# A change to a kernel

A Trainium2 kernel in Tile. Each change is traced through the code before it is run; then its result is given, and at the end why.

## The inputs

From the reference program:

~~~python
D_MODEL = 1024
BATCH = 1
SEQ = 512
DEPTH = 2
GRID_W = 64
CTX_LEN = 256
MIX_W = D_MODEL
DA_HEAD_DIM = 64
DA_W = MIX_W // 2
DA_HEADS = DA_W // (2 * DA_HEAD_DIM)
FN_W = MIX_W - DA_W
FN_GROUPS = 4
FN_GW = FN_W // FN_GROUPS
Q_BLOCK = 128
ROPE_THETA = 10000.0
ROPE_AXIS_DIM = DA_HEAD_DIM // 2
HY_FILTER_EMB = 33
HY_FILTER_HIDDEN = 64
HY_DECAY_TARGET = 1e-2
HY_FAST_DECAY = 0.3
HY_SLOW_DECAY = 1.5
FFN_HIDDEN = ((8 * D_MODEL // 3 + 127) // 128) * 128
N_MOD = 6
LN_EPS = 1e-5
F32 = jnp.float32
kernel_name = 'hybrid_diffattn_fnet_hyena_convffn_dit'
~~~

The reference program's inputs, by name, type and shape:

~~~text
x: float32 [1, 512, 1024]
c: float32 [1, 1024]
ctx: float32 [1, 256, 1024]
c_ctx: float32 [1024]
mod_w: float32 [2, 1024, 6144]
mod_b: float32 [2, 6144]
ln1_g: float32 [2, 1024]
ln1_b: float32 [2, 1024]
ln2_g: float32 [2, 1024]
ln2_b: float32 [2, 1024]
ffn_w_in: float32 [2, 1024, 5632]
ffn_conv_w: float32 [2, 3, 5632]
ffn_conv_b: float32 [2, 5632]
ffn_w_out: float32 [2, 2816, 1024]
da_w_in: float32 [1, 1024, 2048]
da_w_out: float32 [1, 1024, 1024]
da_lam_q1: float32 [1, 64]
da_lam_k1: float32 [1, 64]
da_lam_q2: float32 [1, 64]
da_lam_k2: float32 [1, 64]
da_subln_g: float32 [1, 128]
hy_w_in: float32 [1, 1024, 3072]
hy_conv_w: float32 [1, 3, 3072]
hy_conv_b: float32 [1, 3072]
hy_f_w1: float32 [1, 33, 64]
hy_f_b1: float32 [1, 64]
hy_f_w2: float32 [1, 64, 64]
hy_f_b2: float32 [1, 64]
hy_f_w3: float32 [1, 64, 64]
hy_f_b3: float32 [1, 64]
hy_f_freq: float32 [1, 64]
hy_f_w4: float32 [1, 64, 2048]
hy_d: float32 [1, 1024]
hy_w_out: float32 [1, 1024, 1024]
~~~

## The kernel

This version passes the check below. Parts that the changes do not touch are left out, as marked.

~~~python
import math
from contextlib import ExitStack, contextmanager
import numpy as np
import concourse.bass as bass
import concourse.tile as tile
from concourse import mybir
from concourse.masks import make_identity
F32 = mybir.dt.float32
F32R = mybir.dt.float32r
AF = mybir.ActivationFunctionType
ALU = mybir.AluOpType
AX = mybir.AxisListType
PSUM = bass.MemoryType.PSUM
DRAM = bass.MemoryType.DRAM
D = 1024
L = 512
LC = 256
KD = D // 128
FH = 2816
NF = FH // 128
NH = 4
EPS = 1e-5
ALPHA = 4.0**0.25
LAM0 = 0.2
POST = 0.8
TWO_PI = 2.0 * math.pi
MAGIC = 12582912.0
# ... lines 28 to 30 left out
def r12(a):
    u = np.ascontiguousarray(a, np.float32).view(np.uint32)
    u = (u + np.uint32(0x7FF) + ((u >> np.uint32(12)) & np.uint32(1))) & np.uint32(0xFFFFF000)
    return u.view(np.float32)
def parts(a):
    a = np.asarray(a, np.float64)
    hi = r12(a.astype(np.float32))
    lo = r12((a - hi.astype(np.float64)).astype(np.float32))
    return np.stack([hi, lo])
# ... lines 40 to 93 left out
def layouts(I):
    A = {}
# ... lines 96 to 138 left out
    return A
MODB0, FCV0, HCV0, HD0, SG0 = 0, 96, 96 + 16 * NF, 192 + 16 * NF, 200 + 16 * NF
class Trunk:
    WB = 4
    NS = 6
    EARLY = 2
    slot = 0
    ATT = "SFLV.SFLVM.VSFLM.SFLVM.SFLVM.SFLVM.SFLVM.SFLVM.SFLVM.LVMS.SFFLVM.SFLVMF.SLVM.SFLVM.SFLVM.SVFLM"
    HY = "GPGSIPSPISPGISGxI"
    def __init__(self, tc, I, out, dbg=None):
        self.tc, self.nc, self.I, self.out, self.dbg = tc, tc.nc, I, out, dbg or {}
    def dump(self, name, ap):
        if name in self.dbg:
            self.nc.sync.dma_start(self.dbg[name], ap)
    def pool(self, name, bufs=1, **kw):
        return self.tc.tile_pool(name=name, bufs=bufs, reuse_waits="tile", **kw)
    def bank(self, tag, bufs, name, n=1):
        shape = [128, 512] if n == 1 else [128, n, 512]
        return self.ps.tile(shape, F32, tag=tag, bufs=bufs, name=name)
    def big(self, name, slot=None):
        if slot is None:
            slot = self.slot % 4
            self.slot += 1
        return self.bank(f"big{slot}", 1, name, 2)
    def h_tiles(self, name):
        return tuple(
            Halves([self.H.tile([128, 4, L], F32R, tag=f"h{x}{i}", name=f"{name}{x}{i}") for i in range(2)])
            for x in "hl"
        )
    def raw(self, src, name):
        t = self.W.tile([128, 2048], F32, tag="raw", bufs=3, name=name)
        self.nc.sync.dma_start(t if len(src.shape) == 2 else t.rearrange("p (k d) -> p k d", k=2), src)
        return t
    def constant(self, pool, src, shape, name, **kw):
        ts = []
        for i in range(2):
            t = pool.tile(shape, F32R, name=f"{name}{i}", **kw)
            self.nc.gpsimd.dma_start(t, src[i])
            ts.append(t)
        return ts
    def sub(self, lo, src, hi, eng="dve"):
        e = self.nc.vector if eng == "dve" else self.nc.gpsimd
        return e.tensor_tensor(lo, src, hi.bitcast(F32), op=ALU.subtract)
    def split(self, hi, lo, src, eng="dve"):
        return self.nc.scalar.copy(hi, src), self.sub(lo, src, hi, eng)
    @contextmanager
    def behind(self, on=True):
        with ExitStack() as es:
            for ins in self.fence if on else ():
                es.enter_context(self.tc.issue_after(ins.ins))
            yield
    def wtile(self, tag, shape, name):
        n = self.turn.get(tag, 0)
        self.turn[tag] = n + 1
        n %= sum(b for _, b in self.rings)
        for pool, bufs in self.rings:
            if n < bufs:
                return pool.tile(shape, F32R, tag=tag, bufs=bufs, name=name)
            n -= bufs
    def wsplit(self, raw, name, take=(None, None)):
        hs, ls = [], []
        for i in range(2):
            h, l = ((take[i] or self.wtile)(f"w{x}", [128, 1024], f"{name}{x}{i}") for x in "hl")
            self.split(h, l, raw[:, i * 1024 : (i + 1) * 1024])
            hs.append(h)
            ls.append(l)
        return hs, ls
    def mm3(self, ps, lh, ll, rh, rl, first=True, last=True):
        mm = self.nc.tensor.matmul
        mm(ps, ll, rh, start=first, stop=False, skip_group_check=True)
        mm(ps, lh, rl, start=False, stop=False, skip_group_check=True)
        mm(ps, lh, rh, start=False, stop=last, skip_group_check=True)
    def proj(self, outs, w):
        hs, ls = w
        for k in range(KD):
            for ps, col, th, tl, cols in outs:
                o = (k % 4) * 256 + col * 128
                self.mm3(
                    ps, hs[k // 4][:, o : o + 128], ls[k // 4][:, o : o + 128], th[:, k, cols], tl[:, k, cols],
                    k == 0, k == KD - 1,
                )
    def tiny(self, tag, n):
        t = self.sm.tile([128, n], F32, tag=tag, bufs=2, name=tag)
        return [t[:, i : i + 1] for i in range(n)]
    def rstd(self, r, var, eps, scale=1.0):
        nc = self.nc
        nc.scalar.activation(r, var, AF.Sqrt, bias=eps, scale=scale)
        nc.vector.reciprocal(r, r)
    def mod_jobs(self, l, piece):
        nc = self.nc
        acc = self.cst.tile([128, D], F32, tag="acc", name=f"acc{l}{piece}")
        nc.gpsimd.memset(acc, 0.0)
        nc.sync.dma_start(acc[0:1], self.I["modb"][l : l + 1, piece * D : (piece + 1) * D])
        for k in range(0, KD, 2):
            w = self.raw(self.I["modw"][l, piece, k : k + 2].rearrange("k p d -> p k d"), f"mw{l}{piece}{k}")
            for i in range(2):
                c = self.cT[:, k + i, 0:1]
                nc.vector.scalar_tensor_tensor(acc, w[:, i * D : (i + 1) * D], c, acc, op0=ALU.mult, op1=ALU.add)
            yield
        for _ in range(2):
            yield
        if piece in (2, 5):
            g = self.cst.tile([128, D], F32, tag="gate", name=f"g{l}{piece}")
            for h in range(2):
                ps = self.spare(f"pmr{h}")
                hs = slice(h * 512, (h + 1) * 512)
                nc.tensor.matmul(ps, self.ones[:, 0:1].broadcast_to((128, 128)), acc[:, hs], start=True, stop=True)
                nc.scalar.copy(g[:, hs], ps)
            self.mods[l, piece, 0] = g
        else:
            ps = self.spare("pmf")
            for m in range(KD):
                nc.tensor.matmul(
                    ps[:, 2 * m : 2 * m + 2], acc[:, m * 128 : (m + 1) * 128], self.ones[:, 0:2], start=True,
                    stop=True, skip_group_check=True,
                )
            m = self.mod_tile(l, piece, 0)
            nc.vector.tensor_scalar(m, ps[:, 0:16:2], 1.0 if piece in (1, 4) else 0.0, None, op0=ALU.add)
            self.mods[l, piece, 0] = m
        yield
    def mod_queue(self, pieces):
        for l, piece in pieces:
            yield from self.mod_jobs(l, piece)
    def mod_step(self, n=1):
        for _ in range(n):
            next(self.modq, None)
    def mod(self, l, piece):
        while (l, piece, 0) not in self.mods:
            next(self.modq)
        return self.mods[l, piece, 0]
    def mod_tile(self, l, piece, s):
        return self.cst.tile([128, KD], F32, tag=f"mod{piece}{s}", name=f"mod{l}{piece}{s}")
    def ln_rows(self, l, which, scale):
        rows = []
        for i in range(2):
            t = self.rows.tile([128, D], F32, tag=f"row{i}", name=f"ln{l}{which}{i}")
            self.nc.sync.dma_start(t, self.I["ln"][l, 2 * which + i : 2 * which + i + 1].broadcast_to((128, D)))
            if scale != 1.0:
                self.nc.gpsimd.tensor_scalar(t, t, scale, 0.0, op0=ALU.mult, op1=ALU.add)
            rows.append(t)
        return rows
    def run(self):
        nc, tc, I = self.nc, self.tc, self.I
        with ExitStack() as es:
            enter = es.enter_context
            self.cst = enter(tc.tile_pool(name="cst", bufs=1))
            self.sm = enter(tc.tile_pool(name="sm", bufs=1))
            self.W = enter(tc.tile_pool(name="W", bufs=1))
            self.rings, self.turn = [(self.W, self.WB)], {}
            self.H = enter(tc.tile_pool(name="H", bufs=1))
            self.dr = enter(tc.tile_pool(name="dr", bufs=1, space=DRAM))
            self.mods = {}
            self.modq = self.mod_queue([(0, 4), (0, 3)])
            hp = enter_pool(self.pool("hc", side="right"))
            ch = hp.pool.tile([128, KD, LC], F32R, name="ch")
            cl = hp.pool.tile([128, KD, LC], F32R, name="cl")
            mp = enter_pool(self.pool("mT"))
            mT = Cols(mp.pool, [4, 5, 6, 7, 0, 1, 2, 3], "mT")
            with tc.tile_pool(name="ps0", bufs=1, space=PSUM) as self.ps:
                with self.pool("start") as sp:
                    th, tl = self.start(sp)
            with self.pool("ps1", space=PSUM) as self.ps:
                self.spare = lambda name: self.bank("pj", 2, name)
                with self.pool("att") as self.p:
                    fp, rest = self.attention(th, tl, ch, cl, mT, hp)
                fp.close()
# ... lines 305 to 307 left out
            xd = [self.dr.tile([4, 128, D], F32, name=f"xd{i}") for i in range(3)]
# ... lines 309 to 311 left out
            self.spare = lambda name: self.big(name)[:, 0]
            with self.pool("s1") as self.sp, self.pool("tmp1") as self.tmp, self.pool("rows1") as self.rows:
                th, tl = self.h_tiles("f0")
                self.mixed(0, rest, xs, th, tl)
            mp.close()
            self.modq = self.mod_queue([(0, 5), (1, 1), (1, 0), (1, 4)])
            xp.close()
            fp = enter_pool(self.pool("filt", side="right"))
            with self.pool("hid0") as hp, self.pool("u0") as self.tmp:
                hid = self.ffn_in(0, hp, th, tl, self.filters(fp.pool, hp))
                fp.close()
# ... lines 323 to 327 left out
            xp.close()
            self.modq = self.mod_queue([(1, 2), (1, 3)])
            vp = enter_pool(self.pool("yx"))
            y = Cols(vp.pool, range(KD), "yx")
            with self.pool("hy") as p:
                pp, rest = self.hyena(p, th, tl, y, pp)
            pp.close()
# ... lines 335 to 338 left out
            self.spare = lambda name: self.big(name)[:, 0]
            with self.pool("tmp2") as self.tmp, self.pool("s2") as self.sp, self.pool("rows2") as self.rows:
                th, tl = self.h_tiles("f1")
                self.mixed(1, rest, xs, th, tl)
            vp.close()
            self.modq = self.mod_queue([(1, 5)])
            xp.close()
            with self.pool("hid1") as hp, self.pool("u1") as self.tmp:
                hid = self.ffn_in(1, hp, th, tl, iter(()))
                xp = enter_pool(self.pool("X3", side="right"))
# ... lines 349 to 353 left out
    def start(self, p):
        nc, I = self.nc, self.I
        c16 = self.sm.tile([16, 128], F32, name="c16")
        nc.scalar.dma_start(c16, I["cc"])
        self.pp = self.cst.tile([128, I["pp"].shape[1]], F32, name="pp")
        xn, mw = {}, {}
        def load_mods(piece, k):
            n = (1 - piece) * 4 + k // 2
            if n < 3:
                w = self.W.tile([128, 2, D], F32, tag="raw", bufs=3, name=f"mw0{piece}{k}")
            else:
                w = p.tile([128, 2, D], F32, tag=f"mw{n}", name=f"mw0{piece}{k}")
            nc.sync.dma_start(w, I["modw"][0, piece, k : k + 2].rearrange("k p d -> p k d"))
            for i in range(2):
                mw[piece, k + i] = w[:, i]
        def load_x(i):
            xn[i] = p.tile([128, 2, D], F32, tag=f"xn{i}", name=f"xin{i}")
            nc.sync.dma_start(xn[i], I["x"][256 * (i - 1) : 256 * i].rearrange("(t p) d -> p t d", p=128))
# ... lines 372 to 376 left out
        self.ident = self.cst.tile([128, 128], F32, name="ident")
        make_identity(nc, self.ident)
        self.ones = self.cst.tile([128, 2], F32, name="ones")
        nc.vector.memset(self.ones, 1.0)
        self.eps = self.cst.tile([128, 2], F32, name="eps")
# ... lines 382 to 384 left out
        ps = self.bank("po", 1, "pc")
        nc.tensor.transpose(ps[:, 0:16], c16, self.ident[0:16, 0:16])
        self.cT = self.cst.tile([128, KD, 2], F32, name="cT")
        nc.vector.tensor_copy(self.cT, ps[:, 0:16].rearrange("p (s k) -> p k s", s=2))
        def norm(i):
            for t in range(2):
                self.plain_norm(xn[i][:, t], f"{i}{t}")
        def mods(piece):
            ps = self.bank("pm", 2, f"pm{piece}", 2)
            m2 = self.cst.tile([128, 2, 512], F32, tag=("gate", "acc")[piece], name=f"m2{piece}")[0:2]
            for c in range(0, KD, 2):
                for h in range(2):
                    for k in (c, c + 1):
                        w = mw[piece, k][:, h * 512 : (h + 1) * 512]
                        nc.tensor.matmul(ps[0:2, h], self.cT[:, k], w, start=(k == 0), stop=(k == KD - 1))
                yield
            nc.scalar.copy(m2[:, 0], ps[0:2, 0])
            nc.vector.tensor_copy(m2[:, 1], ps[0:2, 1])
            pt = self.bank("po", 1, f"pmt{piece}")
            o = MODB0 + piece * 8
            ms = [self.mod_tile(0, piece, i) for i in range(2)]
            for h in range(2):
                for m in range(4):
                    x = 4 * h + m
                    nc.tensor.transpose(
                        pt[:, 2 * x : 2 * x + 2], m2[:, h, m * 128 : (m + 1) * 128], self.ident[0:2, 0:2]
                    )
            for i in range(2):
                nc.vector.tensor_tensor(ms[i], pt[:, i:16:2], self.pp[:, o : o + 8], op=ALU.add)
                if piece == 1:
                    nc.vector.tensor_scalar(ms[i], ms[i], 1.0, None, op0=ALU.add)
                self.mods[0, piece, i] = ms[i]
            yield
        def step(g, n):
            for _ in range(n):
                next(g, None)
        th, tl = self.h_tiles("m0")
        up = {}
        def lift(k):
            up[k] = self.bank("sc", 3, "pt")
            for t in range(4):
                nc.tensor.transpose(
                    up[k][:, t * 128 : (t + 1) * 128], xn[1 + t // 2][:, t % 2, k * 128 : (k + 1) * 128], self.ident
                )
        def fill(k):
            sc, sh = (self.mods[0, x, 0][:, k : k + 1] for x in (1, 0))
            f = p.tile([128, L], F32, tag="f1", bufs=2, name=f"f1{k}")
            if k % 2:
                nc.vector.tensor_scalar(f, up[k], sc, sh, op0=ALU.mult, op1=ALU.add)
            else:
                nc.scalar.activation(f, up[k], AF.Identity, scale=sc, bias=sh)
            self.split(th[:, k, :], tl[:, k, :], f)
        ms, mb = mods(1), mods(0)
        step(ms, 1)
        for _ in self.filter_head(p):
# ... lines 440 to 454 left out
    def plain_norm(self, x, name):
        nc = self.nc
        st = self.sm.tile([128, 2, 8], F32, tag=f"st{name[-1]}", bufs=2, name="st" + name)
        for s in range(2):
            nc.vector.bn_stats(st[:, s, 0:6], x[:, s * 512 : (s + 1) * 512])
        mu, var, r = (st[:, 0, 6:7], st[:, 0, 7:8], st[:, 1, 6:7])
        nc.vector.bn_aggr(st[:, 0, 6:8], st[:, :, 0:6])
        self.rstd(r, var, self.eps[:, 0:1])
        nc.vector.tensor_scalar(x, x, mu, r, op0=ALU.subtract, op1=ALU.mult)
    def gate_rows(self):
        nc = self.nc
        acc = self.cst.tile([128, D], F32, tag="acc", name="acc02")
        nc.sync.dma_start(acc[1:2], self.I["modb"][0:1, 2 * D : 3 * D])
        ps = self.first_blk
# ... lines 469 to 477 left out
        g = self.cst.tile([128, D], F32, tag="gate", name="g02")
# ... lines 479 to 484 left out
    def context(self, xc, ch, cl):
        for half in range(2):
            pt = self.bank("blk", 2, "blk", 3).rearrange("p a b -> p (a b)")
            for k in range(4):
                for t in range(2):
                    o = k * LC + t * 128
                    c = (4 * half + k) * 128
                    self.nc.tensor.transpose(pt[:, o : o + 128], xc[t][:, c : c + 128], self.ident)
            for k in range(4):
                kk = 4 * half + k
                sc, sh = (self.mods[0, x, 1][:, kk : kk + 1] for x in (1, 0))
                f = self.p.tile([128, LC], F32, tag="e0", bufs=2, name="fc")
                self.nc.scalar.activation(f, pt[:, k * LC : (k + 1) * LC], AF.Identity, scale=sc, bias=sh)
                self.split(ch[:, kk, :], cl[:, kk, :], f)
    def sine(self, p, ps, i, out):
        nc = self.nc
        ab = p.tile([128, 2, 256], F32, tag="ev", bufs=2, name=f"sa{i}")
        a, b = ab[:, 0], ab[:, 1]
        nc.vector.tensor_scalar(a, ps, self.fb[:, i : i + 1], self.fb[:, 3:4], op0=ALU.add, op1=ALU.mult)
        nc.vector.tensor_scalar(b, a, 1.0 / TWO_PI, MAGIC, op0=ALU.mult, op1=ALU.add)
        nc.vector.tensor_scalar(b, b, -MAGIC, None, op0=ALU.add)
        for c in (C1, C2, C3):
            nc.vector.scalar_tensor_tensor(a, b, -c, a, op0=ALU.mult, op1=ALU.add)
        nc.vector.tensor_scalar(a, a, 3.1415925, -3.1415925, op0=ALU.min, op1=ALU.max)
        nc.scalar.activation(out, a, AF.Sin)
    def filter_head(self, p):
        nc, I = self.nc, self.I
        z = p.tile([66, 256], F32, tag="h", bufs=4, name="z")
        nc.scalar.dma_start(z, I["k_z"])
        fw = p.tile([128, 3, 128], F32, tag="h", bufs=4, name="fw")
        nc.scalar.dma_start(fw, I["fw"])
        fb = p.tile([128, 4], F32, name="fb")
        nc.scalar.dma_start(fb, I["fb"])
        self.fb = fb
        yield
        cur = z
        for i in range(3):
            ps = self.bank("po", 1, "pz")[:, 0:256]
            nc.tensor.matmul(ps, fw[0:66, 0] if i == 0 else fw[:, i], cur, start=True, stop=True)
            nx = p.tile([128, 256], F32, tag="h", bufs=4, name=f"hd{i}")
            self.sine(p, ps, i, nx)
            cur = nx
        hi = p.tile([128, 256], F32R, tag="h", bufs=4, name="hdh")
        nc.scalar.copy(hi, cur)
        self.sub(cur, cur, hi)
        self.hst = self.cst.tile([128, 2, 256], F32R, name="hst")
        for i in range(2):
            half = slice(i * 64, (i + 1) * 64)
            nc.scalar.copy(self.hst[0:64, i], hi[half].bitcast(F32))
            nc.vector.tensor_copy(self.hst[64:128, i], cur[half])
        yield
    def filters(self, p, hp):
        nc, I = self.nc, self.I
# ... lines 538 to 542 left out
        self.kd = self.dr.tile([4, 4, 128, 2, 256], F32, name="kd")
        self.rn = self.cst.tile([128, KD, 2], F32, name="rn")
        fw4 = I["fw4"].rearrange("p (b c) -> p b c", b=2)
        yield
        for qt in range(4):
            cs = slice(qt * 256, (qt + 1) * 256)
            dec = p.tile([128, 4, 1, 256], F32, tag="dec", name=f"dec{qt}")
            nc.sync.dma_start(dec, I["k_decay"][qt])
            raw = p.tile([128, 2, 256], F32, tag="h", bufs=3, name=f"w4r{qt}")
            for i in range(2):
                nc.sync.dma_start(raw[i * 64 : (i + 1) * 64], fw4[:, :, cs])
            w4 = p.tile([128, 2, 256], F32, tag="h", bufs=3, name=f"w4{qt}")
            nc.vector.tensor_tensor(w4[:, 0], raw[:, 0], raw[:, 1], op=ALU.add)
            nc.vector.tensor_tensor(w4[:, 1], raw[:, 0], raw[:, 1], op=ALU.subtract)
            w4h, w4l = (p.tile([128, 2, 256], F32R, tag=f"w4{x}", name=f"w4{x}{qt}") for x in "hl")
            self.split(w4h, w4l, w4)
            hh, hl = (p.tile([128, 4, 2, 256], F32R, tag=f"h{x}", name=f"h{x}{qt}") for x in "hl")
            nacc = p.tile([128, 256], F32, tag="nacc", name=f"nacc{qt}")
            for half in range(2):
# ... lines 562 to 567 left out
                for e in range(2):
                    tt = 2 * half + e
                    h = p.tile([128, 2, 256], F32, tag="h", bufs=3, name=f"h{qt}{tt}")
# ... lines 571 to 581 left out
                    else:
                        nc.vector.tensor_tensor(h[:, 0], h[:, 0], h[:, 1], op=ALU.max)
                        nc.gpsimd.tensor_tensor(nacc, nacc, h[:, 0], op=ALU.add)
                yield
            for s, (q, o) in enumerate(((0, 3), (2, 1))):
                k2 = [p.tile([128, 2, 256], F32, tag=f"k2{i}", name=f"k2{qt}{s}{i}") for i in range(2)]
# ... lines 588 to 597 left out
                for r in range(2):
                    ps = pk[:, r].rearrange("p (e c) -> p e c", e=2)
                    ev = p.tile([128, 256], F32, tag="ev", name="ev")
# ... lines 601 to 606 left out
                if s == 0:
                    yield
            ps = self.spare("pn")
            for j in range(2):
# ... lines 611 to 616 left out
            nc.vector.tensor_scalar(rs[:, :, 1], rs[:, :, 0], -1.0, None, op0=ALU.mult)
            yield
    def attention(self, th, tl, ch, cl, mT, hp):
        nc, I, p = self.nc, self.I, self.p
        rope = p.tile([128, 2, L], F32, name="rope")
        nc.scalar.dma_start(rope, I["k_rope"])
        lam = p.tile([128, 4, 64], F32, tag="kf", name="lam")
        nc.scalar.dma_start(lam, I["lam"].broadcast_to((128, 256)))
        nc.vector.tensor_tensor(lam[:, 0:2], lam[:, 0:2], lam[:, 2:4], op=ALU.mult)
        ls = self.sm.tile([128, 2], F32, name="ls")
        nc.vector.tensor_reduce(ls, lam[:, 0:2], axis=AX.X, op=ALU.add)
        nc.scalar.activation(ls, ls, AF.Exp)
        nlam = self.sm.tile([128, 1], F32, name="nlam")
        nc.vector.tensor_tensor(nlam, ls[:, 1:2], ls[:, 0:1], op=ALU.subtract)
        nc.vector.tensor_scalar(nlam, nlam, -LAM0, None, op0=ALU.add)
        gp = self.sm.tile([128, 1], F32, name="gp")
# ... lines 633 to 637 left out
        self.ql = [p.tile([128, L], F32R, name=f"ql{s}") for s in range(2)]
# ... lines 639 to 641 left out
        for i, _ in enumerate(self.project_qk(0, *src, between=lambda: self.context(xc, ch, cl))):
            if i == 0:
                for t in range(2):
                    xc.append(p.tile([128, D], F32, tag=f"pt{t}", name=f"xc{t}"))
# ... lines 646 to 648 left out
        for _ in self.project_tokens(0, 0, src):
            pass
        def fillers():
            yield from self.project_qk(1, *src)
            yield from self.project_qk(2, *src)
            yield from self.project_tokens(0, 1, src)
            yield from self.project_qk(3, *src)
            hp.close()
            self.fp = enter_pool(self.pool("fc", side="right"))
            fs = self.constant(self.fp.pool, I["k_fseq"], [128, 4, L], "fs")
            ft = p.tile([128, 2, 2, 128], F32R, tag="rsw", name="fc")
# ... lines 660 to 662 left out
            for g in range(2):
                yield from self.project_tokens(1, g, src[2:])
            for g in range(2):
                yield from self.fourier(g, self.v[1, g], fs, fc, mT)
        fill = fillers()
        last, later = None, None
        for b, ops in enumerate(self.ATT.split(".")):
            h, t = divmod(b, 4)
            cur = None
            for op in ops:
                if op == "S":
                    if t == 0:
                        Q, K = self.split_qk(h)
                    cur = (h, t, *self.softmax(h, t, Q, K))
                elif op == "F":
                    next(fill, None)
                elif op == "L" and later:
                    self.scale_heads(*later, mT)
# ... lines 681 to 683 left out
                elif op == "M":
                    self.mod_step(1)
            last = cur
        if later:
            self.scale_heads(*later, mT)
        next(fill, None)
        later = self.values(*last, mT)
        for _ in fill:
# ... lines 692 to 695 left out
    def roped(self, ps, out, name):
        nc = self.nc
        s = self.p.tile([128, L], F32, tag="rsw", name=name)
        nc.vector.stream_shuffle(s, ps, [(i + 16) % 32 for i in range(32)])
        nc.vector.tensor_tensor(out, ps, self.rope[:, 0], op=ALU.mult)
        nc.vector.tensor_tensor(s, s, self.rope[:, 1], op=ALU.mult)
        nc.vector.tensor_tensor(out, out, s, op=ALU.add)
    def project_qk(self, h, ch, cl, th, tl, between=None):
# ... lines 704 to 706 left out
        ps = self.bank("pj", 2, "pq")
        self.proj([(ps, 0, th, tl, al)], w)
        q = p.tile([128, L], F32, tag="qr", name=f"qr{h}")
        self.roped(ps, q, f"q{h}")
        yield
        kf = p.tile([128, LC + L], F32, tag="kf", name=f"kf{h}")
        ps = self.bank("pj", 2, "pk")
# ... lines 714 to 717 left out
        ps = self.bank("pj", 2, "pkc")
        self.proj([(ps[:, cx], 1, ch, cl, cx)], w)
        nc.scalar.copy(kf[:, 0:LC], ps[:, cx])
        self.qk[h] = q, kf
        yield
    def project_tokens(self, which, pair, srcs):
        p = self.p
# ... lines 725 to 729 left out
        else:
            oh, ol = (p.tile([128, n, 256], F32R, tag=f"v{x}", bufs=2, name=name + x) for x in "hl")
        self.v[which, pair] = oh, ol
        for i in range(0, n, 2):
# ... lines 734 to 743 left out
            self.split(oh[:, i : i + 2], ol[:, i : i + 2], ps)
            yield
    def split_qk(self, h):
        nc, p = self.nc, self.p
        qr, kf = self.qk[h]
        Q, K = [], []
        for s in range(2):
            a, b = slice(64 * s, 64 * s + 64), slice(64 - 64 * s, 128 - 64 * s)
            qh = p.tile([128, L], F32R, tag=f"qh{s}", name=f"qh{h}{s}")
# ... lines 753 to 756 left out
            ks = p.tile([128, LC + L], F32R, tag=f"ks{s}", name=f"ks{h}{s}")
# ... lines 758 to 761 left out
        self.sums = self.sm.tile([128, 4], F32, tag="sums", bufs=2, name=f"sums{h}")
        return Q, K
    def softmax(self, h, t, Q, K):
        nc, p = self.nc, self.p
        LK = LC + L
# ... lines 767 to 776 left out
        ps = [blk[:, s * LK : (s + 1) * LK] for s in range(2)]
        for s in range(2):
            nc.vector.tensor_reduce(nm[s], ps[s], axis=AX.X, op=ALU.max, negate=True)
        for s in range(2):
            e.append(p.tile([128, LK], F32, tag=f"e{s}", bufs=2 - s, name=f"e{s}"))
# ... lines 782 to 786 left out
    def values(self, h, t, blk, e, sums, mT):
        nc, p = self.nc, self.p
        NK = (LC + L) // 128
        if t % 2 == 0:
            self.pt = [p.tile([128, NK, 256], F32R, tag=f"pt{i}", name=f"pt{h}{t}{i}") for i in range(2)]
        pth, ptl = self.pt
        for k in range(NK):
            ks = slice(k * 128, (k + 1) * 128)
            nc.tensor.transpose(blk[:, ks], e[:, ks], self.ident)
        os = slice((t % 2) * 128, (t % 2 + 1) * 128)
        self.split(pth[:, :, os], ptl[:, :, os], blk[:, 0 : NK * 128].rearrange("p (k q) -> p k q", k=NK))
# ... lines 798 to 806 left out
        if t == 1:
            self.sq = p.tile([128, L], F32, tag="sq", name=f"sq{h}")
# ... lines 809 to 812 left out
        ps = self.bank("pj", 2, "prs")
# ... lines 814 to 824 left out
    def scale_heads(self, h, sums, mT):
        nc = self.nc
        pr = self.bank("pj", 2, "pr")
        for t in range(4):
            nc.tensor.matmul(
                pr[:, t * 128 : (t + 1) * 128], sums[:, t : t + 1].broadcast_to((128, 128)), self.ident, start=True,
                stop=True, skip_group_check=True,
            )
        nc.vector.scalar_tensor_tensor(mT[:, h], pr, self.gp, mT[:, h], op0=ALU.mult, op1=ALU.mult)
    def fourier(self, pair, fx, fs, fc, mT):
        nc = self.nc
        ax = {}
        for g in range(2):
# ... lines 838 to 842 left out
            self.split(ax[g][:, 0], ax[g][:, 1], pa)
        yield
        for g in range(2):
            f = mT[:, NH + 2 * pair + g]
# ... lines 847 to 853 left out
            nc.vector.tensor_tensor(f[:, 1:256], f[:, 1:256], pi[:, 1:256], op=ALU.subtract)
        yield
    def ahead(self, srcs, name, th, tl):
        ws = [self.wsplit(self.raw(src, f"{name}{j}"), f"{name}{j}") for j, src in enumerate(srcs)]
        yield
        self.begun = [self.big("pf", 1 + j) for j in range(len(srcs))]
        for c, cols in enumerate((slice(0, 256), slice(256, 512))):
            for j, (w, ps) in enumerate(zip(ws, self.begun)):
                for i in range(2):
                    self.proj([(ps[:, i, cols], i, th, tl, cols)], w)
                if j == c == 0:
                    yield
        yield
    def out_stage(self, l, which, src, wsrc, order, pre, head, spill=None):
        nc = self.nc
# ... lines 869 to 871 left out
        def prepare(i, shared, spare):
# ... lines 873 to 883 left out
            elif spill:
                sh = self.sp.tile([128, L], F32R, tag="sh", bufs=self.NS, name="sh")
                sl = spill() if i else self.cst.tile([128, L], F32R, tag="acc", name="sl")
# ... lines 887 to 889 left out
            else:
                sh, sl = (self.sp.tile([128, L], F32R, tag=f"s{x}", bufs=3, name=f"s{x}") for x in "hl")
# ... lines 892 to 896 left out
        def rest(xs, th, tl, tail, shared, spare, nxt):
# ... lines 898 to 900 left out
            def accumulate(t, k):
                sh, sl, wh, wl = ops[k]
                ts = slice(t * 128, (t + 1) * 128)
                for i, (a, b) in enumerate(((sl, wh), (sh, wl), (sh, wh))):
                    for h in range(2):
                        nc.tensor.matmul(
                            py[t][:, h], a[:, ts], b[:, h * 512 : (h + 1) * 512], start=(k == 0 and i == 0),
                            stop=(k == n - 1 and i == 2), skip_group_check=True,
                        )
            def finish(t):
                self.norm_tile(l, which, t, py[t], xs[t], junk, lng, lnb, th, tl)
                xs.done(t)
                if nxt and t >= 2:
                    next(nxt)
            for i in range(n):
                if i >= len(pre):
# ... lines 917 to 921 left out
                if which:
                    self.mod_step(1)
            if nxt:
                next(nxt)
            junk = self.cst.tile([128, 2, 512], F32, tag="acc", name=f"junk{l}{which}")
            for t in range(4):
                for i in range(n - tail, n):
                    accumulate(t, i)
                if t:
                    finish(t - 1)
            finish(3)
        return rest
    def norm_tile(self, l, which, t, py, x, junk, lng, lnb, th, tl):
        nc = self.nc
        final = th is None
        e = self.eps[:, 0:1] if final else self.eps[:, 1:2]
        name = f"{l}{which}{t}"
        y = self.tmp.tile([128, D], F32, tag="tmp0", bufs=2, name="y" + name)
        s1, m1, v1, r1, s2, m2, v2, r2 = self.tiny(f"sv{t % 2}{t // 2}", 8)
        xh, yh = (a.rearrange("p (a b) -> p a b", a=2) for a in (x, y))
        al = 1.0 if l or which else ALPHA
        nc.vector.scalar_tensor_tensor(yh, xh, al, py, op0=ALU.mult, op1=ALU.add, accum_out=s1)
        nc.vector.tensor_scalar(m1, s1, -1.0 / D, None, op0=ALU.mult)
        nc.scalar.activation(junk, yh, AF.Square, bias=m1, accum_out=v1)
        self.rstd(r1, v1, self.eps[:, 0:1], 1.0 / D)
        nc.vector.scalar_tensor_tensor(x, y, m1, lng, op0=ALU.add, op1=ALU.mult)
        nc.vector.scalar_tensor_tensor(
            x, x, r1, lnb, op0=ALU.mult, op1=ALU.add, **({} if final else {"accum_out": s2})
        )
        if final:
            nc.sync.dma_start(self.out[0, t * 128 : (t + 1) * 128], x)
            return
        nl, sc, sh = (l, 4, 3) if which == 0 else (l + 1, 1, 0)
        sc, sh = self.mod(nl, sc), self.mod(nl, sh)
        nc.vector.tensor_scalar(m2, s2, -1.0 / D, None, op0=ALU.mult)
        nc.scalar.activation(y, x, AF.Square, bias=m2, accum_out=v2)
        self.rstd(r2, v2, e, 1.0 / D)
        nc.vector.tensor_tensor(m2, m2, r2, op=ALU.mult)
        nc.scalar.activation(y, x, AF.Identity, scale=r2, bias=m2)
        pt = self.big("pt", 0)
        for k in range(KD):
            nc.tensor.transpose(
                pt[:, k // 4, (k % 4) * 128 : (k % 4 + 1) * 128], y[:, k * 128 : (k + 1) * 128], self.ident
            )
        ts = slice(t * 128, (t + 1) * 128)
        f = self.tmp.tile([128, KD, 128], F32, tag="tmp1", bufs=1 if which == 0 else 2, name="f" + name)
        for k in range(KD):
            ps = pt[:, k // 4, (k % 4) * 128 : (k % 4 + 1) * 128]
            a, b = sc[:, k : k + 1], sh[:, k : k + 1]
            if k % 2:
                nc.vector.tensor_scalar(f[:, k], ps, a, b, op0=ALU.mult, op1=ALU.add)
            else:
                nc.scalar.activation(f[:, k], ps, AF.Identity, scale=a, bias=b)
        for a in (slice(0, 4), slice(4, 8)):
            self.fence = self.split(th[:, a, ts], tl[:, a, ts], f[:, a])
    def mixed(self, l, rest, xs, th, tl):
        with self.pool(f"W3{l}") as pool:
            spare = lambda tag, shape, name, dt=F32R: pool.tile(shape, dt, tag="w3", bufs=10, name=name)
            g = self.ahead([self.I["ffi"][l, j] for j in range(self.EARLY)], f"wi{l}", th, tl)
            rest(xs, th, tl, 6, 5, spare, g)
    def conv(self, ps, col, out):
        nc = self.nc
        w = self.pp[:, col : col + 4]
        nc.scalar.activation(out, ps, AF.Identity, scale=w[:, 1:2], bias=w[:, 3:4])
        nc.vector.scalar_tensor_tensor(out[:, 1:], ps[:, : L - 1], w[:, 0:1], out[:, 1:], op0=ALU.mult, op1=ALU.add)
        nc.vector.scalar_tensor_tensor(
            out[:, : L - 1], ps[:, 1:], w[:, 2:3], out[:, : L - 1], op0=ALU.mult, op1=ALU.add
        )
    def ffn_in(self, l, hp, th, tl, side):
        nc, I = self.nc, self.I
        hid = []
        self.scratch = lambda shape, name, dt=F32: hp.tile(shape, dt, tag="hid", bufs=NF // 2, name=name)
        next(side, None)
        for j in range(NF):
            if j < self.EARLY:
                ps = self.begun[j]
            else:
                with self.behind(j < self.EARLY + 2):
                    w = self.wsplit(self.raw(I["ffi"][l, j], f"wi{l}{j}"), f"wi{l}{j}")
                ps = self.big("pf")
                for i in range(2):
                    self.proj([(ps[:, i], i, th, tl, slice(0, L))], w)
            for _ in range(2 if j >= self.EARLY else 0):
                next(side, None)
            u = self.tmp.tile([128, 2, L], F32, tag=f"tmp{j % 2}", bufs=2, name="u")
            for i in range(2):
                self.conv(ps[:, i], FCV0 + (l * 2 * NF + i * NF + j) * 4, u[:, i])
            nc.scalar.activation(u[:, 0], u[:, 0], AF.Gelu)
            if j % 2 == 0:
                hid.append(self.scratch([128, 2, L], f"hid{l}{j // 2}"))
            nc.vector.tensor_tensor(hid[j // 2][:, j % 2], u[:, 0], u[:, 1], op=ALU.mult)
            if l or j < 11:
                self.mod_step(1 if j >= 3 or l == 0 else 0)
            else:
                self.mod_step(1 + j % 2)
        for _ in side:
            pass
        self.mod_step(40)
        return hid
    def ffn_out(self, l, hp, hid, xs, nxt, extra=None):
        I = self.I
        n = [0]
        def spare(tag, shape, name, dt=F32R):
            n[0] += 1
            if extra and n[0] <= 2:
                return extra.tile(shape, dt, tag="w4", bufs=2, name=name)
            return hp.tile(shape, dt, tag="hid", bufs=NF // 2, name=name)
        more = 1 if extra else 0
        with self.pool(f"s{l}") as self.sp, self.pool(f"rowsf{l}") as self.rows:
            src = lambda k: hid[k // 2][:, k % 2]
            th, tl, g = None, None, None
            if nxt:
                th, tl = self.h_tiles(nxt)
                g = self.ahead([I["hyxv"][j] for j in range(2)], "wv", th, tl)
            self.out_stage(l, 1, src, I["ffo"][l], range(NF), [], 1)(xs, th, tl, 5 + more, 4 + more, spare, g)
        return th, tl
    def hyena(self, p, th, tl, y, pp):
        nc, I = self.nc, self.I
        fw = self.constant(p, I["k_fwd"], [128, 2048], "fw")
        iv = self.constant(p, I["k_inv"], [128, 8, 256], "iv")
        al = slice(0, L)
        def project(qt):
            v = p.tile([128, 2, L], F32, tag="v", bufs=2, name=f"v{qt}")
            pmh = p.tile([128, 4, 256], F32R, tag="pmh", name=f"pmh{qt}")
            pml = p.tile([128, 4, 256], F32R, tag="pml", name=f"pml{qt}")
            for jj in range(2):
                j = 2 * qt + jj
                if qt:
                    w = self.wsplit(self.raw(I["hyxv"][j], f"wv{j}"), f"wv{j}")
                    ps = [self.bank("px", 4, "px") for _ in range(2)]
                else:
                    ps = [self.begun[j][:, i] for i in range(2)]
                u = p.tile([128, L], F32, tag="u", bufs=2, name="u")
                for i in range(2):
                    if qt:
                        self.proj([(ps[i], i, th, tl, al)], w)
                    self.conv(ps[i], HCV0 + (8 * (i + 1) + j) * 4, v[:, jj] if i else u)
                    self.mod_step(1 if qt else 0)
                nc.vector.tensor_tensor(v[:, jj], v[:, jj], u, op=ALU.mult)
                f = p.tile([128, 2, 256], F32, tag="f", name="f")
                rev = v[:, jj, 511:255:-1]
                nc.vector.tensor_tensor(f[:, 0], v[:, jj, 0:256], rev, op=ALU.add)
                nc.vector.tensor_tensor(f[:, 1], v[:, jj, 0:256], rev, op=ALU.subtract)
                pt = self.bank("sp", 2, "pt", 2) if qt else self.big("pt")
                for i in range(4):
                    nc.tensor.transpose(
                        pt[:, 0, i * 128 : (i + 1) * 128], f[:, i // 2, (i % 2) * 128 : (i % 2 + 1) * 128], self.ident
                    )
                cs = slice(jj * 128, (jj + 1) * 128)
                self.split(pmh[:, :, cs], pml[:, :, cs], pt[:, 0].rearrange("p (a b) -> p a b", a=4))
            return v, pmh, pml
        def spectra(qt, v, pmh, pml):
            yh = p.tile([128, 8, 256], F32R, tag="yh", name=f"yh{qt}")
            yl = p.tile([128, 8, 256], F32R, tag="yl", name=f"yl{qt}")
            for q in range(4):
                kk = p.tile([128, 2, 256], F32, tag="kk", bufs=2, name="kk")
                nc.sync.dma_start(kk, self.kd[qt, q])
                ps = self.bank("sp", 2, "puw", 2)[:, :, 0:256]
                for uw in range(2):
                    pm = 2 * (uw ^ (q // 2))
                    for kt in range(2):
                        c0 = ((kt * 4 + q) * 2 + uw) * 128
                        self.mm3(
                            ps[:, uw], fw[0][:, c0 : c0 + 128], fw[1][:, c0 : c0 + 128], pmh[:, pm + kt],
                            pml[:, pm + kt], kt == 0, kt == 1,
                        )
                a = p.tile([128, 2, 256], F32, tag="ya", name="ya")
                b = p.tile([128, 2, 256], F32, tag="yb", name="yb")
                nc.vector.tensor_tensor(a, ps, kk[:, 0:1].broadcast_to((128, 2, 256)), op=ALU.mult)
                nc.vector.tensor_tensor(b, ps, kk[:, 1:2].broadcast_to((128, 2, 256)), op=ALU.mult)
                nc.vector.tensor_tensor(a[:, 0], a[:, 0], b[:, 1], op=ALU.add)
                nc.vector.tensor_tensor(a[:, 1], a[:, 1], b[:, 0], op=ALU.subtract)
                self.split(yh[:, 2 * q : 2 * q + 2], yl[:, 2 * q : 2 * q + 2], a)
            return qt, v, yh, yl
        def gates(qt):
            w = self.wsplit(self.raw(I["hyx0"][qt], f"wx{qt}"), f"wx{qt}")
            big = None if qt else self.big("px")
            for i in range(2):
                ps = self.bank("px", 4, "px") if qt else big[:, i]
                self.proj([(ps, i, th, tl, al)], w)
                self.conv(ps, HCV0 + (2 * qt + i) * 4, y[:, 2 * qt + i])
                self.mod_step(1 if qt else 0)
        def invert(qt, v, yh, yl):
            for jj in range(2):
                j = 2 * qt + jj
                js = slice(jj * 128, (jj + 1) * 128)
                ps = self.bank("sp", 2, "psd", 2)
                for sd in range(2):
                    for q in range(4):
                        yi = 2 * q + ((q // 2) ^ sd)
                        self.mm3(
                            ps[:, sd, 0:256], yh[:, yi, js], yl[:, yi, js], iv[0][:, yi], iv[1][:, yi], q == 0, q == 3
                        )
                o = p.tile([128, L], F32, tag="o", name="o")
                sm = p.tile([128, 256], F32, tag="sm", name="sm")
                nc.scalar.mul(sm, ps[:, 0, 0:256], self.rn[:, j, 0:1])
                dd = ps[:, 1, 0:256]
                nc.vector.scalar_tensor_tensor(o[:, 0:256], dd, self.rn[:, j, 0:1], sm, op0=ALU.mult, op1=ALU.add)
                nc.vector.scalar_tensor_tensor(
                    o[:, 511:255:-1], dd, self.rn[:, j, 1:2], sm, op0=ALU.mult, op1=ALU.add
                )
                self.dump(f"yc{j}", o)
                dj = self.pp[:, HD0 + j : HD0 + j + 1]
                nc.vector.scalar_tensor_tensor(o, v[:, jj], dj, o, op0=ALU.mult, op1=ALU.add)
                nc.vector.tensor_tensor(y[:, j], o, y[:, j], op=ALU.mult)
        parts, specs, count = {}, {}, dict.fromkeys("GPSI", 0)
        for op in self.HY:
            if op == "x":
                sh, sl = (p.tile([128, 2, L], F32R, tag=f"pm{x}", name=f"pre{x}") for x in "hl")
                pre = [(sh[:, i], sl[:, i]) for i in range(2)]
                rest = self.out_stage(1, 0, lambda k: y[:, k], I["hyo"], range(KD), pre, 2, y.spill)
                continue
            qt = count[op]
            count[op] += 1
            if op == "G":
                gates(qt)
            elif op == "P":
                parts[qt] = project(qt)
                if qt == 0:
                    pp.close()
                    pp = enter_pool(self.pool("ps3", space=PSUM))
                    self.ps = pp.pool
                    self.spare = lambda name: self.bank("sp", 2, name, 2)[:, 0]
            elif op == "S":
                specs[qt] = spectra(qt, *parts[qt])
            else:
                invert(*specs[qt])
        return pp, rest
class Cols:
    def __init__(self, pool, order, name):
        self.pool, self.name = pool, name
        self.tiles = {k: pool.tile([128, L], F32, tag="col", bufs=KD, name=f"{name}{k}") for k in order}
    def spill(self):
        return self.pool.tile([128, L], F32R, tag="col", bufs=KD, name=self.name + "l")
    def __getitem__(self, at):
        p, k, *rest = at
        return self.tiles[k][(p, *rest)]
class Rows:
    def __init__(self, k, pool, src, dst, bufs):
        self.k, self.pool, self.src, self.dst, self.bufs, self.tiles = k, pool, src, dst, bufs, {}
        for t in range(bufs):
            self.load(t)
    def load(self, t):
        self.tiles[t] = self.pool.tile([128, D], F32, tag=f"x{t % self.bufs}", name=f"x{t}")
        self.k.nc.sync.dma_start(self.tiles[t], self.src(t))
    def __getitem__(self, t):
        return self.tiles[t]
    def done(self, t):
        if self.dst is not None:
            self.k.nc.sync.dma_start(self.dst[t], self.tiles[t])
        if t + self.bufs < 4:
            self.load(t + self.bufs)
class Halves:
    def __init__(self, tiles):
        self.tiles = tiles
    def __getitem__(self, at):
        p, k, *rest = at
        if isinstance(k, slice):
            return self.tiles[k.start // 4][(p, slice(None), *rest)]
        return self.tiles[k // 4][(p, k % 4, *rest)]
class enter_pool:
    def __init__(self, cm):
        self.cm = cm
        self.pool = cm.__enter__()
    def close(self):
        self.cm.__exit__(None, None, None)
def kernel(**inputs):
# ... lines 1189 to 1193 left out
    for name, a in {**given, **shape_constants()}.items():
        arrays["in_" + name] = np.ascontiguousarray(a)
        aps[name] = nc.dram_tensor("in_" + name, a.shape, mybir.dt.from_np(a.dtype), kind="ExternalInput").ap()
    out = nc.dram_tensor("out", (1, L, D), F32, kind="ExternalOutput").ap()
    with tile.TileContext(nc) as tc:
        Trunk(tc, aps, out).run()
    return run_bass_kernel_spmd(nc, [arrays], core_ids=[0]).results[0]["out"]
~~~

## The check

Each version is built for the chip and then run in the instruction-level simulator with its race detector on. The run must end, and the outputs must be finite and agree with the reference within bounds. A version can fail by a data race, a semaphore race, a deadlock, NaN or inf, wrong values, a read of memory that it has not written, or a refusal by the build. The simulator fills memory that was never written with NaN and refuses most reads of bytes that still belong to an earlier tile. Tile gives a tile its slot at its first write; tiles of one tag take their slots in the order in which the code first writes them, while other ready work may be reordered; a deadlock over slots is found when the kernel is built.

## Change 1, to the kernel above

~~~diff
--- before.py
+++ after.py
@@ -234,8 +234,8 @@
             for i in range(2):
                 c = self.cT[:, k + i, 0:1]
                 nc.vector.scalar_tensor_tensor(acc, w[:, i * D : (i + 1) * D], c, acc, op0=ALU.mult, op1=ALU.add)
-            yield
-        for _ in range(2):
+                yield
+        for _ in range(4):
             yield
         if piece in (2, 5):
             g = self.cst.tile([128, D], F32, tag="gate", name=f"g{l}{piece}")
@@ -256,11 +256,16 @@
             nc.vector.tensor_scalar(m, ps[:, 0:16:2], 1.0 if piece in (1, 4) else 0.0, None, op0=ALU.add)
             self.mods[l, piece, 0] = m
         yield
+        yield
     def mod_queue(self, pieces):
         for l, piece in pieces:
             yield from self.mod_jobs(l, piece)
     def mod_step(self, n=1):
-        for _ in range(n):
+        for _ in range(2 * n):
+            next(self.modq, None)
+    def mod_after(self, ins):
+        self.fence = (ins,)
+        with self.behind():
             next(self.modq, None)
     def mod(self, l, piece):
         while (l, piece, 0) not in self.mods:
@@ -961,12 +966,12 @@
         pt = self.big("pt", 0)
         for k in range(KD):
             nc.tensor.transpose(
-                pt[:, k // 4, (k % 4) * 128 : (k % 4 + 1) * 128], y[:, k * 128 : (k + 1) * 128], self.ident
+                pt[:, k % 2, (k // 2) * 128 : (k // 2 + 1) * 128], y[:, k * 128 : (k + 1) * 128], self.ident
             )
         ts = slice(t * 128, (t + 1) * 128)
         f = self.tmp.tile([128, KD, 128], F32, tag="tmp1", bufs=1 if which == 0 else 2, name="f" + name)
         for k in range(KD):
-            ps = pt[:, k // 4, (k % 4) * 128 : (k % 4 + 1) * 128]
+            ps = pt[:, k % 2, (k // 2) * 128 : (k // 2 + 1) * 128]
             a, b = sc[:, k : k + 1], sh[:, k : k + 1]
             if k % 2:
                 nc.vector.tensor_scalar(f[:, k], ps, a, b, op0=ALU.mult, op1=ALU.add)
@@ -984,7 +989,7 @@
         w = self.pp[:, col : col + 4]
         nc.scalar.activation(out, ps, AF.Identity, scale=w[:, 1:2], bias=w[:, 3:4])
         nc.vector.scalar_tensor_tensor(out[:, 1:], ps[:, : L - 1], w[:, 0:1], out[:, 1:], op0=ALU.mult, op1=ALU.add)
-        nc.vector.scalar_tensor_tensor(
+        return nc.vector.scalar_tensor_tensor(
             out[:, : L - 1], ps[:, 1:], w[:, 2:3], out[:, : L - 1], op0=ALU.mult, op1=ALU.add
         )
     def ffn_in(self, l, hp, th, tl, side):
@@ -1055,8 +1060,9 @@
                 for i in range(2):
                     if qt:
                         self.proj([(ps[i], i, th, tl, al)], w)
-                    self.conv(ps[i], HCV0 + (8 * (i + 1) + j) * 4, v[:, jj] if i else u)
-                    self.mod_step(1 if qt else 0)
+                    ins = self.conv(ps[i], HCV0 + (8 * (i + 1) + j) * 4, v[:, jj] if i else u)
+                    if qt:
+                        self.mod_after(ins)
                 nc.vector.tensor_tensor(v[:, jj], v[:, jj], u, op=ALU.mult)
                 f = p.tile([128, 2, 256], F32, tag="f", name="f")
                 rev = v[:, jj, 511:255:-1]
@@ -1099,8 +1105,9 @@
             for i in range(2):
                 ps = self.bank("px", 4, "px") if qt else big[:, i]
                 self.proj([(ps, i, th, tl, al)], w)
-                self.conv(ps, HCV0 + (2 * qt + i) * 4, y[:, 2 * qt + i])
-                self.mod_step(1 if qt else 0)
+                ins = self.conv(ps, HCV0 + (2 * qt + i) * 4, y[:, 2 * qt + i])
+                if qt:
+                    self.mod_after(ins)
         def invert(qt, v, yh, yl):
             for jj in range(2):
                 j = 2 * qt + jj
@@ -1123,7 +1130,7 @@
                 self.dump(f"yc{j}", o)
                 dj = self.pp[:, HD0 + j : HD0 + j + 1]
                 nc.vector.scalar_tensor_tensor(o, v[:, jj], dj, o, op0=ALU.mult, op1=ALU.add)
-                nc.vector.tensor_tensor(y[:, j], o, y[:, j], op=ALU.mult)
+                self.mod_after(nc.vector.tensor_tensor(y[:, j], o, y[:, j], op=ALU.mult))
         parts, specs, count = {}, {}, dict.fromkeys("GPSI", 0)
         for op in self.HY:
             if op == "x":
@@ -1146,6 +1153,7 @@
                 specs[qt] = spectra(qt, *parts[qt])
             else:
                 invert(*specs[qt])
+        self.mod_step(40)
         return pp, rest
 class Cols:
     def __init__(self, pool, order, name):
~~~

### Trace

1. Hunks in order.
 - `mod_jobs`: the `yield` moves inside `for i in range(2)`, `range(2)` becomes `range(4)`, and a second closing `yield` is added. Tags touched in SBUF: `raw` (3 buffers), `acc` (1), `gate`, `mod{piece}0`.
 - `mod_step` takes `2 * n` steps. The new `mod_after` sets `self.fence` and takes one step inside `behind()`.
 - `norm_tile`: `pt` is indexed `[k % 2, k // 2]` at both the write and the read, in tag `big0` (two banks).
 - `conv` returns its last instruction.
 - `project` and `gates`: `mod_after(ins)` replaces `mod_step(1)` when `qt` is nonzero.
 - `invert`: `mod_after` on the final multiply.
 - End of `hyena`: `mod_step(40)`.

2. Step count per piece. Old: 4 + 2 + 1 = 7 yields. New: 8 + 4 + 2 = 14. Old step 7 carried the PSUM work. New step 13 carries it, step 14 is empty, and step 15 starts the next piece. `mod_step(1)` therefore does one old step whenever it starts aligned. Both halves of one `raw` tile are then traced back to back, so `ffn_in` and `rest` see the old order. The `ATT` string has 15 `M`, which is 30 steps against 28 for (0,4) and (0,3), so that queue drains before `norm_tile` asks for it. The queue of four pieces is drained by the `mod_step` calls in `ffn_in`. The `while` in `mod` stops as soon as the key exists, and could only shift alignment by one; here the keys it needs are already present.

3. Hyena steps. `self.modq = self.mod_queue([(1, 2), (1, 3)])`, so 28 steps. `HY` is G0 P0 G1 S0 I0 P1 S1 P2 I1 S2 P3 G2 I2 S3 G3 x I3.
 - G1: 1, 2. I0: 3, 4. P1: 5 to 8. P2: 9 to 12. I1: 13, 14.
 - P3: 15 to 18. G2: 19, 20. I2: 21, 22. G3: 23, 24. I3: 25, 26.
 The closing `mod_step(40)` runs 27 and 28, then `next(self.modq, None)` returns None. G0 and P0 take none, as before.

4. Can a `raw` tile held across a yield block the ring of three? A mod tile is loaded at an odd step and last read at the next even one. Pairs: (1,2) both in G1 after its only `raw`; (3,4) both in I0, which loads none; (5,6) in P1 for jj=0; (7,8) in P1 for jj=1; (15,16) and (17,18) in P3; (19,20) in G2; (21,22) in I2. No weight `raw` falls between the two halves of any pair. The ring order is for example wx1, m1, m3, wv2, m5, wv3: wv3 waits at most on m3, whose last read is behind I0's second multiply, earlier in the code. Nothing waits forward.

5. Does the fence close a cycle? `self.fence = (ins,)` names an instruction already traced, and `for ins in self.fence` takes `.ins` of it, as is done with the result of `sub`. `conv` now returns the result of `scalar_tensor_tensor`; `invert` passes that of `tensor_tensor`. The edges go from VectorE instructions in the step to an earlier VectorE instruction. The memset on GpSimd, the DMAs on sync and the matmuls get no edge of this kind. Every edge points backward in the code.

6. Is a leftover fence misused? `ffn_in` uses `self.behind(j < self.EARLY + 2)` for j = 2 and 3. For l = 1, `norm_tile` runs after hyena in `mixed` and sets `self.fence = self.split(...)`, so the value left by `invert` is gone.

7. PSUM at step 13, in I1 with jj = 0. `self.spare` there is `self.bank("sp", 2, name, 2)[:, 0]`, set in P0. The preceding `psd` is fully read by the time the multiply on `y[:, j]` is traced, because `sm` and the two writes of `o` come before. `pmr0`, `pmr1`, then the next `psd` take turns in two slots, each released by earlier code. Banks: px 4 + sp 2 x 2 = 8, unchanged. Step 27 uses the same `spare` before `return pp, rest`; the pool is closed after that by `pp.close()` in `run`.

8. Order of values. Piece (1,2) is a gate; its tile is stored at step 13, before `x` calls `out_stage`, whose use of it lies in lines left out. Piece (1,3) is stored at step 27, before `mixed(1, ...)` reaches `self.mod(nl, sh)` in `norm_tile`. (1,4) came from the earlier queue. Does the accumulation suffer? `acc` gets the same 8 products in the same order, each reading and writing `acc`, so Tile orders them.

9. Tag `acc`, one buffer. `acc` of (1,3) is first written at step 15, after step 13's matmuls on the old one. It now lives past `x` to step 27, where formerly it ended sooner. Does `x` write that tag? `pre` takes its tiles from `pm{x}`; the `sl` of tag `acc` is for `i` equal to 0 with `spill`, and the lines around that branch are left out. Even if written there, it would wait for step 27's matmuls, which need only `acc`, `ones` and an `sp` bank, none derived from `sl`. `junk1...` is created in `rest`, after the drain. No circular wait appears.

10. `norm_tile` indices. k = 0 goes to bank 0, columns 0 to 128; k = 1 to bank 1, the same columns; k = 7 to bank 1, columns 384 to 512. Eight distinct areas, with write and read formulas identical. Odd k is read by VectorE, all in bank 1; even k by ScalarE, all in bank 0. The Trainium skill's PSUM page calls two engines on one bank and quadrant a collision; the two readers now use different banks. Against the transposes, both sides are accesses of one tracked tile, so Tile orders them by bank. These transposes accumulate nothing, so here a cleared written-bit costs no data.

11. Operands and space. No new tile, shape or engine appears: the added instructions are the old ones in other places. SBUF does not grow.

12. Weighing. No step leaves a fault standing. The riskiest new access is the second half of a mod `raw` tile, read one fenced step after the first; it is closed by the pairing in step 4 and the backward edges in step 5. The longer life of `acc` is closed by `self.mod_step(40)` before `return pp, rest`. What remains uncertain is the left-out part of `out_stage`. The forecast is that the version passes.

Verdict before the run: it passes the check (chance of passing: 90 in 100).

### Result

The version passed the check.

## Why change 1 passed

A near version deadlocked:

~~~text
DeadlockException: Deadlock detected!
Tile pmf_8050 (needed by I-8051, InstMatmult from kernel.py::251) is waiting for a slot of tag 'big3' of pool 'ps4' (bufs=1); all of that tag's slots are held by py3_7839.
Tile x2_8090 (needed by I-8091, InstDMACopy from kernel.py::1173) is waiting for a slot of tag 'x0' of pool 'X1' (bufs=1); all of that tag's slots are held by x0_7807.
Tile x3_8166 (needed by I-8167, InstDMACopy from kernel.py::1173) is waiting for a slot of tag 'x1' of pool 'X1' (bufs=1); all of that tag's slots are held by x1_7809.
[cut]
~~~

From that version to this one:

~~~diff
--- before.py
+++ after.py
@@ -265,5 +265,5 @@
             next(self.modq, None)
     def mod_after(self, ins):
-        self.fence = ()
+        self.fence = (ins,)
         with self.behind():
             next(self.modq, None)
@@ -1154,4 +1154,5 @@
             else:
                 invert(*specs[qt])
+        self.mod_step(40)
         return pp, rest
 class Cols:
~~~

Rule, from the code and the message: a mod piece needing a `big` bank must finish before `rest` fills those banks with its `py` tiles. `modq` for hyena holds (1,2) and (1,3), 14 steps each, and (1,3) does its PSUM work at step 27 of 28. Without the last line, G1, P1, P2, P3, G2 and G3 give 2+4+4+4+2+2 = 18 and the four `invert` calls give 8: 26 in all. So (1,3) is unstored when `norm_tile` runs `self.mod(nl, sh)`. The next step then calls `self.spare`, now `self.big(name)[:, 0]`.

The near version shows this: `pmf_8050` waits for tag `big3` of `ps4`, held by `py3_7839`. That bank is freed only after `finish(3)`, behind the `finish(0)` that needs the mod. The `x0` and `x1` waits follow: `xs.done` reloads those tags, and the uses of the old tiles in `norm_tile` are stuck, likely because `junk` shares the one buffer of tag `acc` with the `acc` of (1,3) that step 27 has still to read. `self.mod_step(40)` runs steps 27 and 28 while `spare` still means tag `sp`.

In the kernel before change 1 the same place was covered by 18 steps against the 14 needed. The fence difference only adds backward order edges; it is not the deadlock's cause (not run alone).

On a chip. No chip run of this version is shown, and a pass in the simulator leaves that open.

The trace in hindsight. The forecast was right. Steps 3 and 8 decided it: 26 steps inside the loop, `mod_step(40)` running 27 and 28, and (1,3) stored before `norm_tile` asks for it. The trace did not say that a missing drain would deadlock on `big3`; step 12 ranked the `raw` pairing as riskiest and credited the drain only with the life of `acc`. Step 9 rested on the left-out lines around the branch with `sl` of tag `acc`; the pass settles that no slot deadlock arises there in the build. Step 8 likewise left the gate's use to left-out lines.

To carry over. When a generator of background work is re-divided into more steps and its calls are moved, recount supply against the step that stores each result, and check which PSUM tag `spare` means if the remainder is pulled on demand.
